# A change to a kernel

A Trainium2 kernel in Tile for eight cores. Each change is traced through the code before it is run; then its result is given, and at the end why.

## The inputs

From the reference program:

~~~python
D_MODEL = 2048
BATCH = 1
SEQ = 256
DEPTH = 1
RET_QK_DIM = 128
RET_V_DIM = 256
RET_HEADS = D_MODEL // RET_V_DIM
RET_QK_WIDTH = RET_HEADS * RET_QK_DIM
RET_WIDTH = RET_HEADS * RET_V_DIM
CHUNK = 128
DIFF_HEAD_DIM = 128
DIFF_V_DIM = 2 * DIFF_HEAD_DIM
DIFF_HEADS = D_MODEL // DIFF_V_DIM
DIFF_QK_WIDTH = DIFF_HEADS * 2 * DIFF_HEAD_DIM
DIFF_WIDTH = DIFF_HEADS * DIFF_V_DIM
Q_BLOCK = 128
ROPE_THETA = 10000.0
NORM_EPS = 1e-6
SUBLN_EPS = 1e-5
SPLIT_SIZES = (RET_QK_WIDTH, RET_QK_WIDTH, RET_WIDTH, RET_WIDTH,
               DIFF_QK_WIDTH, DIFF_QK_WIDTH, DIFF_WIDTH, DIFF_WIDTH,
               D_MODEL, D_MODEL)
SPLIT_POINTS = tuple(int(v) for v in np.cumsum(SPLIT_SIZES)[:-1])
IN_WIDTH = int(sum(SPLIT_SIZES))
kernel_name = 'hybrid_retention_diffattn_gated_block'
_drawn_inputs = setup_float32
def setup_float32(seed: int = 0) -> dict:
    key = jax.random.key(0)
    ks = jax.random.split(key, 12)
    f32 = jnp.float32
    x = jax.random.normal(ks[0], (BATCH, SEQ, D_MODEL), f32)
    norm_w = 1.0 + 0.02 * jax.random.normal(ks[1], (DEPTH, D_MODEL), f32)
    w_in = jax.random.normal(ks[2], (DEPTH, D_MODEL, IN_WIDTH), f32) * D_MODEL ** -0.5
    w_ret_up = jax.random.normal(ks[3], (DEPTH, RET_WIDTH, D_MODEL), f32) * RET_WIDTH ** -0.5
    w_diff_up = jax.random.normal(ks[4], (DEPTH, DIFF_WIDTH, D_MODEL), f32) * DIFF_WIDTH ** -0.5
    w_out = jax.random.normal(ks[5], (DEPTH, D_MODEL, D_MODEL), f32) * D_MODEL ** -0.5
    lambda_q1 = 0.1 * jax.random.normal(ks[6], (DEPTH, DIFF_HEAD_DIM), f32)
    lambda_k1 = 0.1 * jax.random.normal(ks[7], (DEPTH, DIFF_HEAD_DIM), f32)
    lambda_q2 = 0.1 * jax.random.normal(ks[8], (DEPTH, DIFF_HEAD_DIM), f32)
    lambda_k2 = 0.1 * jax.random.normal(ks[9], (DEPTH, DIFF_HEAD_DIM), f32)
    subln_w = 1.0 + 0.02 * jax.random.normal(ks[10], (DEPTH, DIFF_V_DIM), f32)
    final_norm_w = 1.0 + 0.02 * jax.random.normal(ks[11], (D_MODEL,), f32)
    return {'x': x, 'norm_w': norm_w, 'w_in': w_in, 'w_ret_up': w_ret_up,
            'w_diff_up': w_diff_up, 'w_out': w_out, 'lambda_q1': lambda_q1,
            'lambda_k1': lambda_k1, 'lambda_q2': lambda_q2, 'lambda_k2': lambda_k2,
            'subln_w': subln_w, 'final_norm_w': final_norm_w}
def setup_float32(seed=0):
    import zlib
    import numpy as np
    out = dict(_drawn_inputs(seed))
    spreads = {}
    factors = {'norm_w': 3.48,
     'lambda_q1': 30.988,
     'lambda_q2': 4.15,
     'lambda_k2': 5.648,
     'subln_w': 22.432,
     'final_norm_w': 8.457,
     'lambda_k1': 2.671}
    for name, (base, spread) in spreads.items():
        noise = np.random.default_rng([zlib.crc32(name.encode()), seed]).standard_normal(out[name].shape)
        drawn = base * np.exp(spread * noise) if base else spread * noise
        out[name] = jnp.asarray(drawn.astype(out[name].dtype))
    for name, factor in factors.items():
        out[name] = (out[name] * factor).astype(out[name].dtype)
    return out
def setup_inputs():
    return {k: jnp.asarray(v).astype(jnp.bfloat16) for k, v in setup_float32(0).items()}
~~~

## The kernel

This version passes the check below.

~~~python
import contextlib
import math
import numpy as np
import concourse.bass as bass
import concourse.tile as tile
from concourse import masks, mybir
from concourse.replica_groups import get_cc_xor_peer_info
F32 = mybir.dt.float32
BF16 = mybir.dt.bfloat16
F16 = mybir.dt.float16
ALU = mybir.AluOpType
ACT = mybir.ActivationFunctionType
AX = mybir.AxisListType
D = 2048
S = 256
P = 128
KT = 16
R8 = ("core_a", "core_b", "hbm")
GROUPS = [list(range(8))]
def input_shard_spec():
    return {
        "w_ret_up": (None, None, R8),
        "w_diff_up": (None, None, R8),
        "w_out": (None, None, R8),
    }
def _tables():
    pos = np.arange(S, dtype=np.float64)
    ret_f = np.exp(-math.log(10000.0) * np.linspace(0.0, 1.0, 64))
    rope_f = 10000.0 ** (-np.arange(0, 128, 2) / 128.0)
    tabs = np.zeros((64, 4, S), np.float32)
    for i, f in enumerate((ret_f, rope_f)):
        ang = (pos[:, None] * f[None, :]).T
        tabs[:, 2 * i] = np.cos(ang)
        tabs[:, 2 * i + 1] = np.sin(ang)
    dec = np.zeros((8, P, 256), np.float32)
    k = np.arange(P)[:, None]
    j = np.arange(S)[None, :]
    for h in range(8):
        lg = np.log1p(-np.exp2(-5.0 - h))
        dec[h] = np.where(j >= k, np.exp(lg * np.maximum(j - k, 0)), 0.0)
    return tabs.astype(np.float16), dec.astype(np.float16)
def kernel(tc: tile.TileContext, ins: dict, outs: list) -> None:
    nc = tc.nc
    with (
        tc.tile_pool(name="cst", bufs=1) as cst,
        tc.tile_pool(name="wts", bufs=1) as wts,
        tc.tile_pool(name="act", bufs=1) as act,
        tc.tile_pool(name="ps", bufs=8, space=bass.MemoryType.PSUM) as psp,
        tc.manual_schedule(),
        contextlib.ExitStack() as es,
    ):
        _body(tc, nc, ins, outs, cst, wts, act, psp, es)
def _body(tc, nc, ins, outs, cst, wts, act, psp, es):
    V, A, G, T, SY = nc.vector, nc.scalar, nc.gpsimd, nc.tensor, nc.sync
    tabs_np, dec_np = _tables()
    tabs_d = nc.inline_tensor(tabs_np, name="rot_tabs")
    dec_d = nc.inline_tensor(dec_np, name="decay_tab")
    x = ins["x"].rearrange("o (t p) d -> p (o t) d", p=P)
    w_in = ins["w_in"].rearrange("o (k p) n -> p (o k) n", p=P)
    out = outs[0].rearrange("o (t p) d -> p (o t) d", p=P)
    def bank(name, shape, dt=F32):
        return psp.tile(shape, dt, name=name, tag="bank")
    def f2k(name, shape):
        return act.tile(shape, F32, name=name, tag="f2k", bufs=8)
    zero = cst.tile([P, 512], BF16, name="zero")
    V.memset(zero[:], 0.0)
    ident = cst.tile([P, P], BF16, name="ident")
    masks.make_identity(nc, ident[:])
    xchunks = [(0, 2), (2, 4)]
    xs = {}
    def loadx(i, eng):
        a, b = xchunks[i]
        t = act.tile([P, 2, (b - a) * P], BF16, name=f"x{i}")
        eng.dma_start(out=t[:], in_=x[:, :, a * P:b * P])
        for k in range(a, b):
            xs[k] = (t, k - a)
    wd, wq, wv = {}, {}, {}
    def view(off, n, stride):
        w = n * 8
        j0, dj = off // w, stride // w
        return w_in.rearrange("p k (j c) -> p k j c", c=w)[:, :, j0:j0 + dj + 1:dj, :]
    def dma2(eng, t, src):
        if t.shape[1] == 1 or len(t.shape) == 3:
            eng.dma_start(out=t[:], in_=src)
        else:
            for j in range(2):
                eng.dma_start(out=t[:, :, j, :], in_=src[:, :, j, :])
    def w1_parts(ks, pid, alloc=True):
        a, b = ks
        n = b - a
        h256 = bass.ds(pid * 256, 256)
        qa, qb = {0: (0, 2), 1: (0, 0)}.get(a, ks)
        d = q = v = None
        if alloc:
            d = wts.tile([P, n, 2, 256], BF16, name=f"wd{a}")
            if qb > qa:
                q = wts.tile([P, qb - qa, 256], BF16, name=f"wq{a}")
            v = wts.tile([P, n, 2, 256], BF16, name=f"wv{a}")
            for i in range(n):
                wd[a + i] = (d, i)
                wv[a + i] = (v, i)
            for i in range(qb - qa):
                wq[qa + i] = (q, i)
        return (
            (d, view(6144, 256, 2048)[:, a:b, :, h256]),
            (q, w_in[:, qa:qb, 0:2048][:, :, bass.ds((pid % 2) * 1024 + (pid // 2) * 256, 256)] if qb > qa else None),
            (v, view(2048, 256, 8192)[:, a:b, :, h256]),
        )
    pid_a = A.partition_id()
    pid_v = V.partition_id()
    loadx(0, SY)
    loadx(1, SY)
    nw_raw = cst.tile([KT, P], BF16, name="nw_raw")
    G.dma_start(out=nw_raw[:], in_=ins["norm_w"].rearrange("o (k p) -> (o k) p", p=P))
    pid = SY.partition_id()
    p0, p1 = w1_parts((0, 1), pid_a), w1_parts((1, 2), pid_a)
    q0, q1 = w1_parts((0, 1), pid, False), w1_parts((1, 2), pid, False)
    dma2(A, *p0[0])
    dma2(A, *p1[0])
    x_pair = act.tile([P, 2, 2 * P], BF16, name="x_pair")
    A.dma_start(out=x_pair[:], in_=x[:, :, 512:1024][:, :, bass.ds((pid_a % 2) * 256, 256)])
    dma2(A, *p0[1])
    dma2(SY, p0[2][0], q0[2][1])
    dma2(SY, p1[2][0], q1[2][1])
    c2, c4, c8, c12 = (w1_parts(ks, pid) for ks in ((2, 4), (4, 8), (8, 12), (12, 16)))
    a2 = w1_parts((2, 4), pid_a, False)
    dma2(A, c2[0][0], a2[0][1])
    warm = cst.tile([P, 1], F32, name="warm")
    A.activation(warm[:], zero[:, 0:1], ACT.Exp)
    tabs = cst.tile([64, 4, S], F16, name="tabs")
    for i in (1, 2):
        dma2(SY, *c2[i])
    x_own = act.tile([P, 2, P], BF16, name="x_own")
    SY.dma_start(out=x_own[:], in_=x[:, :, D // 2:][:, :, bass.ds(pid * 128, 128)])
    dma2(SY, *c4[0])
    dma2(SY, *c4[2])
    dma2(SY, *c4[1])
    dma2(SY, *c8[0])
    dma2(SY, *c8[1])
    dma2(SY, *c8[2])
    dma2(SY, *c12[1])
    SY.dma_start(out=tabs[:, 0:2, :], in_=tabs_d[:, 0:2, :])
    dma2(SY, *c12[0])
    SY.dma_start(out=tabs[:, 2:4, :], in_=tabs_d[:, 2:4, :])
    for a in (0, 2):
        dma2(SY, c12[2][0][:, a:a + 2], c12[2][1][:, a:a + 2])
    h256 = bass.ds(pid * 256, 256)
    wz, wg = {}, {}
    xres = cst.tile([P, 2, 256], BF16, name="xres")
    fw = cst.tile([P, 256], BF16, name="fw")
    lam_raw = cst.tile([6, P], BF16, name="lam_raw")
    dec = cst.tile([P, 384], F16, name="dec")
    def load_z(a, n):
        t = wts.tile([P, n, 2, 256], BF16, name=f"wz{a}")
        for i in range(n):
            wz[a + i] = (t, i)
        return t, view(4096, 256, 8192)[:, a:a + n, :, h256]
    dma2(SY, *load_z(0, 4))
    dma2(SY, *load_z(4, 4))
    SY.dma_start(out=dec[:, 0:256], in_=dec_d[bass.ds(pid, 1), :, :].rearrange("o p n -> p (o n)"))
    wu = {}
    def load_up(nm, eng, halves=(0, 8)):
        if nm not in wu:
            wu[nm] = wts.tile([P, KT, 256], BF16, name=nm)
        src = ins[nm].rearrange("o (k p) n -> p (o k) n", p=P)
        for a in halves:
            eng.dma_start(out=wu[nm][:, a:a + 8, :], in_=src[:, a:a + 8, :])
    cmask = cst.tile([P, P], BF16, name="cmask")
    masks.make_causal_mask(nc, cmask[:], mask_val=-1e30)
    ones = cst.tile([P, P], F32, name="ones")
    G.memset(ones[:], 1.0)
    onesb = cst.tile([P, P], BF16, name="onesb")
    G.memset(onesb[:], 1.0)
    mhalf = cst.tile([P, 2], F32, name="mhalf")
    G.memset(mhalf[:], -0.5)
    epsf = cst.tile([P, 1], F32, name="epsf")
    G.memset(epsf[:], 1e-6)
    def rsqrt_cols(name, ss, inv_n, eps):
        m = cst.tile([P, 2], F32, name=name + "_m")
        G.tensor_scalar(m[:], ss[:], inv_n, eps, ALU.mult, ALU.add)
        r = cst.tile([P, 2], F32, name=name)
        G.tensor_tensor(r[:], m[:], mhalf[:], ALU.pow)
        return r
    o_ret = act.tile([P, 8, 2, S], BF16, name="o_ret")
    o_diff = act.tile([P, 8, 2, S], BF16, name="o_diff")
    ms = [[act.tile([P, 8, P], BF16, name=f"m_{hf}{cb}") for cb in range(2)] for hf in range(2)]
    h_all = [act.tile([P, 8, 128], F32, name=f"h_{i}") for i in range(2)]
    ss_all = [act.tile([P, 8, n], F32, name=f"ss_{i}") for i, n in ((0, 2), (1, 3))]
    xg = act.tile([P, 8, P + 4], F32, name="xg")
    xq = act.tile([P, 2, 2, P], F32, name="xq")
    rg = act.tile([P, S], BF16, name="rg")
    shared = [t[:] for t in (xg, xq, rg, o_ret, o_diff, *ms[0], *ms[1], *h_all, *ss_all)]
    cc = es.enter_context(tc.collective(replica_groups=GROUPS, shared_outs=shared, sems=12))
    def gather(i, dst, src, pat, wait=()):
        cc.remote_dma_broadcast_einops(dst[:], src[:], remote_sem=cc.sems[i], repeat=pat)
        if wait is not None:
            got = wait or (dst,)
            cc.wait_inc(cc.sems[i], 16 * len(got), acquire=[t[:] for t in got])
    p_dq = bank("p_dq", [P, 2, S])
    p_dk = bank("p_dk", [P, 2, S])
    p_rqk = bank("p_rqk", [P, 2, S])
    p_v = [bank(f"p_v{rt}", [P, 512]) for rt in range(2)]
    for i in range(4):
        pb = (p_dq, p_dk, p_rqk)[i % 3]
        T.matmul(pb[:].rearrange("p a s -> p (a s)"), zero[:, 0:P], zero[:], start=True, stop=i < 1)
    nwp = bank("nwp", [P, KT], BF16)
    nw = cst.tile([P, KT], F32, name="nw")
    ident2 = cst.tile([P, P], BF16, name="ident2")
    V.tensor_scalar(ident2[:], ident[:], 2.0, None, ALU.mult)
    xT = {}
    pt = {}
    ssp = cst.tile([P, 2, 2], F32, name="ssp")
    def squares(c):
        a, b = xchunks[c]
        for rt in range(2):
            junk = act.tile([P, 512], BF16, name="junk", bufs=2)
            A.activation(junk[:, 0:(b - a) * P], xs[a][0][:, rt, :], ACT.Square, accum_out=ssp[:, rt, c:c + 1])
    def transposes(c):
        a, b = xchunks[c]
        p = bank(f"xt{c}", [P, b - a, S], BF16)
        xt = xs[a][0]
        for i in range(b - a):
            for rt in range(2):
                T.transpose(p[:, i, rt * P:(rt + 1) * P], xt[:, rt, i * P:(i + 1) * P], ident[:])
        if c == 0:
            T.transpose(nwp[:], nw_raw[:], ident[:KT, :KT])
            V.tensor_copy(nw[:], nwp[:])
        for i in range(b - a):
            kt = a + i
            t = act.tile([P, S], BF16, name=f"xT{kt}")
            V.tensor_scalar(t[:], p[:, i, :], nw[:, kt:kt + 1], None, ALU.mult)
            xT[kt] = t
        squares(c)
    xo = act.tile([P, P + 4], F32, name="xo")
    par = pid_v % 2
    def swap(dst, src, si, parity):
        for arm in tc.SwitchCoreId([mybir.EngineType.Pool]):
            peer = get_cc_xor_peer_info(arm.logical, 1, node_id_4=arm.node_id_4)
            at = arm.logical % 2 if parity else slice(None)
            cc.remote_dma(dst[:, at], src[:, at], remote_sem=cc.sems[si], pid=peer.peer_pid,
                          routing_id=peer.peer_routing_id, dma_engine_mask=peer.peer_dma_mask)
        cc.wait_inc(cc.sems[si], 16, acquire=[dst[:]])
    def pair_block():
        p = bank("p_pair", [P, 2, S], BF16)
        for i in range(2):
            for rt in range(2):
                T.transpose(p[:, i, rt * P:(rt + 1) * P], x_pair[:, rt, i * P:(i + 1) * P], ident[:])
        nwq = cst.tile([P, 2], F32, name="nwq")
        V.tensor_copy(nwq[:].unsqueeze(1), nw[:, 4:8].rearrange("p (h k) -> p h k", k=2)[:, bass.ds(par, 1), :])
        for i in range(2):
            V.tensor_scalar(xq[:, bass.ds(par, 1), i, :].bitcast(BF16), p[:, i:i + 1, :], nwq[:, i:i + 1], None, ALU.mult)
        swap(xq, xq, 11, True)
        for i in range(4):
            xT[4 + i] = xq[:, i // 2, i % 2, :].bitcast(BF16)
        for rt in range(2):
            junk = act.tile([P, 512], BF16, name="junk", bufs=2)
            A.activation(junk[:, 0:256], x_pair[:, rt, :], ACT.Square, scale=0.5, accum_out=xo[:, P + 2 + rt:P + 3 + rt])
    def own_block():
        p = bank("p_own", [P, S], BF16)
        for rt in range(2):
            T.transpose(p[:, rt * P:(rt + 1) * P], x_own[:, rt, :], ident[:])
        nwo = cst.tile([P, 1], F32, name="nwo")
        V.tensor_copy(nwo[:], nw[:, 8:][:, bass.ds(pid_v, 1)])
        for rt in range(2):
            junk = act.tile([P, 512], BF16, name="junk", bufs=2)
            A.activation(junk[:, 0:P], x_own[:, rt, :], ACT.Square,
                         accum_out=xo[:, P + rt:P + rt + 1])
        V.tensor_scalar(xo[:, 0:P].bitcast(BF16), p[:, 0:S], nwo[:], None, ALU.mult)
        gather(9, xg, xo, "R p c -> S p R c")
        for i in range(8):
            xT[8 + i] = xg[:, i, 0:P].bitcast(BF16)
    def pass_qk(pb, sel, kts):
        for j in range(2):
            for kt in kts:
                if sel is None:
                    q, i = wq[kt]
                    w = q[:, i, j * P:(j + 1) * P]
                else:
                    d, i = wd[kt]
                    w = d[:, i, sel, j * P:(j + 1) * P]
                T.matmul(pb[:, j, :], w, xT[kt][:], start=False, stop=kt == KT - 1 and j == 1)
    def pass_v(kts, between=None):
        for rt in range(2):
            if rt and between:
                between()
            for kt in kts:
                v, i = wv[kt]
                T.matmul(p_v[rt][:], xT[kt][:, rt * P:(rt + 1) * P], v[:, i, :, :].rearrange("p j c -> p (j c)"),
                         start=kt == 0, stop=kt == KT - 1)
    def pass1(a, b):
        pass_qk(p_dq, 0, range(a, b))
        pass_qk(p_dk, 1, range(a, b))
        pass_qk(p_rqk, None, range(a, b))
        pass_v(range(a, b))
    transposes(0)
    transposes(1)
    pass_qk(p_dq, 0, range(0, 2))
    pass_qk(p_dk, 1, range(0, 2))
    pair_block()
    pass_qk(p_rqk, None, range(0, 2))
    pass_v(range(0, 2))
    pass_qk(p_dq, 0, range(2, 4))
    pass_qk(p_dk, 1, range(2, 4))
    pass_qk(p_rqk, None, range(2, 4))
    pass_v(range(2, 4), own_block)
    pass_qk(p_dq, 0, range(4, 8))
    pass_qk(p_dk, 1, range(4, 8))
    pass_v(range(4, 8))
    pass_qk(p_rqk, None, range(4, 8))
    pass_qk(p_dq, 0, range(8, 12))
    for i, nl in enumerate(("lambda_q1", "lambda_k1", "lambda_q2", "lambda_k2")):
        A.dma_start(out=lam_raw[i:i + 1, :], in_=ins[nl][0:1, :])
    A.dma_start(out=lam_raw[4:6, :], in_=ins["subln_w"].rearrange("o (e p) -> (o e) p", p=P))
    pass_qk(p_dk, 1, range(8, 12))
    ss = cst.tile([P, 2], F32, name="ss")
    ssl = cst.tile([P, 2], F32, name="ssl")
    V.tensor_reduce(ssl[:], ssp[:], AX.X, ALU.add)
    V.tensor_reduce(ss[:], xg[:, :, P:P + 4].rearrange("p r (k t) -> p t r k", k=2), AX.XY, ALU.add)
    V.tensor_tensor(ss[:], ss[:], ssl[:], ALU.add)
    r = rsqrt_cols("r", ss, 1.0 / D, 1e-6)
    rhi = cst.tile([P, 2], BF16, name="rhi")
    V.tensor_copy(rhi[:], r[:])
    rlo = cst.tile([P, 2], F32, name="rlo")
    V.tensor_tensor(rlo[:], r[:], rhi[:], ALU.subtract)
    dgs = act.tile([P, 2, 2, P], BF16, name="dgs")
    for i, src in enumerate((r, rlo)):
        for rt in range(2):
            V.tensor_scalar(dgs[:, i, rt, :], ident[:], src[:, rt:rt + 1], None, ALU.mult)
    hr = cst.tile([P, 2], F32, name="hr")
    V.tensor_scalar(hr[:], r[:], 0.5, None, ALU.mult)
    pass_qk(p_rqk, None, range(8, 12))
    def row_bcast():
        rb_ps = bank("rb_ps", [P, S])
        for i in range(2):
            T.matmul(rb_ps[:], onesb[:], dgs[:, i, :, :].rearrange("p t c -> p (t c)"), start=i == 0, stop=i == 1)
        A.copy(rb[:], rb_ps[:])
        for i, E in ((0, V), (2, G)):
            for q in (0, 64):
                E.tensor_tensor(tabr[q:q + 64, i:i + 2, :], tabs[:, i:i + 2, :],
                                rb[0:64].unsqueeze(1).broadcast_to([64, 2, S]), ALU.mult)
    rb = cst.tile([P, S], F32, name="rb")
    tabr = cst.tile([P, 4, S], F32, name="tabr")
    lp = bank("lp", [P, 6], BF16)
    T.transpose(lp[:], lam_raw[:], ident[:6, :6])
    lt = cst.tile([P, 6], F32, name="lt")
    V.tensor_copy(lt[:], lp[:])
    lj = cst.tile([P, 2], F32, name="lj")
    V.tensor_tensor(lj[:], lt[:, 0:4:2], lt[:, 1:4:2], ALU.mult)
    pass_v(range(8, 12), row_bcast)
    pass_qk(p_rqk, None, range(12, 16))
    ls = bank("ls", [P, 2])
    T.matmul(ls[:], ones[:], lj[:], start=True, stop=True)
    le = cst.tile([P, 2], F32, name="le")
    A.activation(le[:], ls[:], ACT.Exp)
    nlam = cst.tile([P, 1], F32, name="nlam")
    pass_qk(p_dq, 0, range(12, 16))
    pass_qk(p_dk, 1, range(12, 16))
    pass_v(range(12, 14))
    pass_v(range(14, 16))
    def rotary(name, pb, ti, swap):
        cos = tabr[:, ti:ti + 1, :].broadcast_to([P, 2, S])
        sin = tabr[:, ti + 1:ti + 2, :].broadcast_to([P, 2, S])
        t1 = f2k(name + "_t1", [P, 2, S])
        t2 = f2k(name + "_t2", [P, 2, S])
        if swap:
            sw = f2k(name + "_sw", [P, 2, S])
            A.activation(sw[0:64], pb[64:128], ACT.Copy, scale=-1.0)
            A.activation(sw[64:128], pb[0:64], ACT.Copy)
        else:
            V.scalar_tensor_tensor(t2[0:64], pb[64:128], -1.0, sin[64:128], ALU.mult, ALU.mult)
            V.tensor_tensor(t2[64:128], pb[0:64], sin[0:64], ALU.mult)
        V.tensor_tensor(t1[:], pb[:], cos, ALU.mult)
        if swap:
            V.tensor_tensor(t2[:], sw[:], sin, ALU.mult)
        return t1, t2
    def rotated(name, ts, E):
        o = act.tile([P, 2, S], BF16, name=name)
        E.tensor_tensor(o[:], ts[0][:], ts[1][:], ALU.add)
        return o
    p_z = [bank(f"p_z{rt}", [P, 512]) for rt in range(2)]
    def zproj(n0, n1):
        for n in range(n0, n1):
            ha, m = divmod(n, KT)
            rt, i8 = divmod(m, 8)
            kt = ha * 8 + i8
            w, i = wz[kt]
            T.matmul(p_z[rt][:], xT[kt][:, rt * P:(rt + 1) * P], w[:, i, :, :].rearrange("p j c -> p (j c)"),
                     start=kt == 0, stop=kt == KT - 1)
    p_g = {}
    def gproj(n0, n1):
        for n in range(n0, n1):
            b, m = divmod(n, 2 * KT)
            cb, kt = divmod(m, KT)
            if n % (2 * KT) == 0:
                p_g[b] = bank(f"p_g{b}", [P, 2, S])
            w, i = wg[kt]
            T.matmul(p_g[b][:, cb, :], w[:, i, b, cb * P:(cb + 1) * P], xT[kt][:], start=kt == 0, stop=kt == KT - 1)
    if True:
        rt1, rt2 = rotary("rqk", p_rqk, 0, False)
        rsend = act.tile([P, S], BF16, name="rsend")
        rqk = act.tile([P, 2, S], BF16, name="rqk")
        own, other = bass.ds(par, 1), bass.ds(1 - par, 1)
        V.tensor_tensor(rsend[:].unsqueeze(1), rt1[:, other, :], rt2[:, other, :], ALU.add)
        swap(rg, rsend, 10, False)
        t, src = load_z(8, 8)
        V.memset(t[:, 0, 0, 0:1], 0.0)
        V.tensor_tensor(rqk[:, own, :], rt1[:, own, :], rt2[:, own, :], ALU.add)
        dma2(SY, t, src)
        vg = view(14336, 256, 2048)[:, :, :, h256]
        gt = [wts.tile([P, 8, 2, 256], BF16, name=f"wg{a}") for a in (0, 8)]
        for b in range(2):
            for n, t in enumerate(gt):
                SY.dma_start(out=t[:, :, b, :], in_=vg[:, n * 8:n * 8 + 8, b, :])
                for i in range(8):
                    wg[n * 8 + i] = (t, i)
        load_up("w_ret_up", SY)
        load_up("w_diff_up", SY, (0,))
        dq = rotated("dq", rotary("dq", p_dq, 2, True), G)
        G.tensor_copy(dec[:, 256:384], dec[:, 0:128])
        dk = rotated("dk", rotary("dk", p_dk, 2, True), V)
        vv = []
        for rt in range(2):
            t = act.tile([P, 512], BF16, name=f"v{rt}")
            A.activation(t[:], p_v[rt][:], ACT.Copy, scale=r[:, rt:rt + 1])
            vv.append(t)
        V.tensor_copy(rqk[:, other, :], rg[:].unsqueeze(1))
        zproj(0, 7)
        V.tensor_tensor(nlam[:], le[:, 1:2], le[:, 0:1], ALU.subtract)
        V.tensor_scalar(nlam[:], nlam[:], -0.2, None, ALU.add)
        scale = 128.0 ** -0.5
        sds = []
        for qb in range(2):
            n = 128 * (qb + 1)
            sd = bank(f"s_d{qb}", [P, 2, n])
            for c in range(2):
                T.matmul(sd[:, c, :], dq[:, c, qb * P:(qb + 1) * P], dk[:, c, 0:n], start=True, stop=True)
            sds.append(sd)
        s_ret = bank("s_ret", [P, 384])
        T.matmul(s_ret[:, 0:256], rqk[:, 1, 0:128], rqk[:, 0, :], start=True, stop=True)
        T.matmul(s_ret[:, 256:384], rqk[:, 1, 128:256], rqk[:, 0, 128:256], start=True, stop=True)
        attn = act.tile([P, 384], BF16, name="attn")
        soft = []
        for qb in range(2):
            sd = sds[qb]
            n = 128 * (qb + 1)
            V.tensor_tensor(sd[:, :, n - P:n], sd[:, :, n - P:n], cmask[:].unsqueeze(1).broadcast_to([P, 2, P]), ALU.add)
            mx = cst.tile([P, 2], F32, name=f"mx{qb}")
            V.tensor_reduce(mx[:], sd[:], AX.X, ALU.max)
            nb = cst.tile([P, 2], F32, name=f"nb{qb}")
            V.tensor_scalar(nb[:], mx[:], -scale, None, ALU.mult)
            pe = act.tile([P, 2, 128 * (qb + 1)], BF16, name=f"pe{qb}")
            sm = cst.tile([P, 2], F32, name=f"sm{qb}")
            for c in range(2):
                A.activation(pe[:, c, :], sd[:, c, :], ACT.Exp, bias=nb[:, c:c + 1], scale=scale,
                             accum_out=sm[:, c:c + 1])
            soft.append((pe, sm))
        pT_ret = act.tile([P, 384], BF16, name="pT_ret")
        V.scalar_tensor_tensor(pT_ret[:], s_ret[:], scale, dec[:], ALU.mult, ALU.mult)
        zproj(7, 18)
        for qb in range(2):
            n = 128 * (qb + 1)
            pe, sm = soft[qb]
            rc = cst.tile([P, 2], F32, name=f"rc{qb}")
            V.reciprocal(rc[:], sm[:])
            rl = cst.tile([P, 1], F32, name=f"rl{qb}")
            V.tensor_tensor(rl[:], rc[:, 1:2], nlam[:], ALU.mult)
            t1 = act.tile([P, n], F32, name=f"at{qb}")
            V.tensor_scalar(t1[:], pe[:, 1, :], rl[:], None, ALU.mult)
            a0 = 128 * qb
            V.scalar_tensor_tensor(attn[:, a0:a0 + n], pe[:, 0, :], rc[:, 0:1], t1[:], ALU.mult, ALU.add)
        def head_out(nm, pT, vcol):
            o_ps = bank(nm + "_o", [P, 2, 256])
            vs = [vv[rt][:, vcol:vcol + 256] for rt in range(2)]
            T.matmul(o_ps[:, 0, :], pT[:, 0:128], vs[0], start=True, stop=True)
            T.matmul(o_ps[:, 1, :], pT[:, 128:256], vs[0], start=True, stop=False)
            T.matmul(o_ps[:, 1, :], pT[:, 256:384], vs[1], start=False, stop=True)
            return o_ps
        def head_stat(nm, o_ps, eps, gain):
            so = cst.tile([P, 2], F32, name=nm + "_so")
            for qb in range(2):
                junk = act.tile([P, 256], BF16, name="junk2", bufs=2)
                A.activation(junk[:], o_ps[:, qb, :], ACT.Square, accum_out=so[:, qb:qb + 1])
            rs = rsqrt_cols(nm + "_rs", so, 1.0 / 256, eps)
            sc = cst.tile([P, 2], F32, name=nm + "_sc")
            return sc, rs, gain
        def head_scale(sc, rs, gain):
            V.scalar_tensor_tensor(sc[:], rs[:], gain, hr[:], ALU.mult, ALU.mult)
            return sc
        def head_gate(ogs, qb, o_ps, sc, zz):
            og = act.tile([P, 256], BF16, name="og", bufs=4)
            V.scalar_tensor_tensor(og[:], o_ps[:, qb, :], sc[:, qb:qb + 1], zz[qb], ALU.mult, ALU.mult)
            ogs.append(og)
        def head_send(nm, ogs, dst, si, wt=None):
            oT_ps = bank(nm + "_oT", [P, 2, S], BF16)
            for qb in range(2):
                for eb in range(2):
                    T.transpose(oT_ps[:, eb, qb * P:(qb + 1) * P], ogs[qb][:, eb * P:(eb + 1) * P], ident[:])
            oT = act.tile([P, 2, S], BF16, name=nm + "_oTs")
            if wt is None:
                A.copy(oT[:], oT_ps[:])
            else:
                for eb in range(2):
                    A.activation(oT[:, eb, :], oT_ps[:, eb, :], ACT.Copy, scale=wt[:, eb:eb + 1])
            gather(si, dst, oT, "R p e s -> S p R e s")
        o_r = head_out("hr", pT_ret, 0)
        sc_r = head_stat("hr", o_r, 1e-6, 1.0)
        zproj(18, 24)
        at_ps = bank("at_ps", [P, 384], BF16)
        for b in range(3):
            T.transpose(at_ps[:, b * P:(b + 1) * P], attn[:, b * P:(b + 1) * P], ident[:])
        pT_diff = act.tile([P, 384], BF16, name="pT_diff")
        A.copy(pT_diff[:], at_ps[:])
        zproj(24, 27)
        o_d = head_out("hd", pT_diff, 256)
        sc_d = head_stat("hd", o_d, 1e-5, 0.8)
        zproj(27, 32)
        zr, zd, og_r, og_d = [], [], [], []
        for rt in range(2):
            th = f2k("th", [P, 512])
            A.activation(th[:], p_z[rt][:], ACT.Tanh, scale=hr[:, rt:rt + 1])
            zz = act.tile([P, 512], BF16, name=f"zz{rt}")
            V.scalar_tensor_tensor(zz[:], th[:], 1.0, p_z[rt][:], ALU.add, ALU.mult)
            zr.append(zz[:, 0:256])
            zd.append(zz[:, 256:512])
            if rt == 0:
                sc_r = head_scale(*sc_r)
            head_gate(og_r, rt, o_r, sc_r, zr)
        sc_d = head_scale(*sc_d)
        for rt in range(2):
            head_gate(og_d, rt, o_d, sc_d, zd)
        gproj(0, 21)
        head_send("hr", og_r, o_ret, 0)
        gproj(21, 27)
        head_send("hd", og_d, o_diff, 1, lt[:, 4:6])
        G.memset(wu["w_diff_up"][:, 8, 0:1], 0.0)
        load_up("w_diff_up", SY, (8,))
        SY.dma_start(out=xres[:], in_=x[:, :, h256])
        SY.dma_start(out=fw[:], in_=ins["final_norm_w"][h256].unsqueeze(0).broadcast_to([P, 256]))
        load_up("w_out", SY)
        gproj(27, 32)
        tg = []
        def gate(b):
            gr = f2k(f"gr{b}", [P, 2, S])
            V.tensor_tensor(gr[:], p_g[b][:], rb[:].unsqueeze(1).broadcast_to([P, 2, S]), ALU.mult)
            t = act.tile([P, 2, S], F32, name=f"tg{b}")
            A.activation(t[:], gr[:], ACT.Tanh, scale=0.5)
            tg.append(t)
        gate(0)
        gproj(32, 64)
        gate(1)
        A.activation(warm[:], epsf[:], ACT.Sqrt)
        u_ret = bank("u_ret", [P, 2, S])
        u_d = [[bank(f"u_d{hf}{cb}", [P, P]) for cb in range(2)] for hf in range(2)]
        def up_ret(cb, rows):
            for kt in range(KT):
                T.matmul(u_ret[:, cb, rows], wu["w_ret_up"][:, kt, cb * P:(cb + 1) * P],
                         o_ret[:, kt // 2, kt % 2, rows], start=kt == 0, stop=kt == KT - 1)
        def up_diff(hf, cb):
            rows = slice(hf * P, (hf + 1) * P)
            for kt in range(KT):
                T.matmul(u_d[hf][cb][:], wu["w_diff_up"][:, kt, cb * P:(cb + 1) * P],
                         o_diff[:, kt // 2, kt % 2, rows], start=kt == 0, stop=kt == KT - 1)
        m1 = f2k("m1", [P, 2, S])
        def mix_ret(cbs, rows):
            V.scalar_tensor_tensor(m1[:, cbs, rows], tg[0][:, cbs, rows], 1.0, u_ret[:, cbs, rows], ALU.add, ALU.mult)
        def mix(hf, cb):
            rows = slice(hf * P, (hf + 1) * P)
            m2 = act.tile([P, P], F32, name=f"m2{hf}{cb}")
            V.scalar_tensor_tensor(m2[:], tg[1][:, cb, rows], 1.0, u_d[hf][cb][:], ALU.add, ALU.mult)
            mx = act.tile([P, P], BF16, name=f"mix{hf}{cb}")
            V.tensor_tensor(mx[:], m2[:], m1[:, cb, rows], ALU.add)
            gather(MSEM[hf][cb], ms[hf][cb], mx, "R p s -> S p R s", () if hf else ms[hf] if cb else None)
        MSEM = [[2, 2], [3, 4]]
        r0, r1, full = slice(0, P), slice(P, S), slice(0, S)
        up_ret(0, full)
        up_ret(1, r0)
        mix_ret(slice(0, 2), r0)
        for cb in range(2):
            up_diff(0, cb)
            mix(0, cb)
        up_ret(1, r1)
        mix_ret(slice(0, 2), r1)
        for cb in range(2):
            up_diff(1, cb)
            mix(1, cb)
        hps = {}
        def residual(hf, i):
            c0, n = pieces[hf][i]
            hps[hf, c0] = bank(f"hp{hf}{c0}", [P, n])
            if on_pe(hf, i):
                T.matmul(hps[hf, c0][:], ident2[:], xres[:, hf, c0:c0 + n], start=True, stop=False)
        pieces = [[(0, 128), (128, 128)], [(0, 128), (128, 64), (192, 64)]]
        hq = [cst.tile([P, len(p)], F32, name=f"hq{i}") for i, p in enumerate(pieces)]
        on_pe = lambda hf, i: hf == 1
        ssem = [5, 6]
        dsem = [7, 8]
        def out_part(hf, i, between=None):
            c0, n = pieces[hf][i]
            hp = hps[hf, c0]
            cols = slice(c0, c0 + n)
            for k in range(KT):
                kt, w = 2 * (k % 8) + k // 8, ms[hf][k // 8][:, k % 8, :]
                T.matmul(hp[:], w, wu["w_out"][:, kt, cols], start=k == 0 and not on_pe(hf, i), stop=k == KT - 1)
            hs = act.tile([P, n // 2], F32, name=f"hs{hf}{c0}")
            junk = act.tile([P, 256], BF16, name="junk3", bufs=2)
            last = i == len(pieces[hf]) - 1
            hv, half = hp, 0.5
            if not on_pe(hf, i):
                hv, half = act.tile([P, n], F32, name=f"hv{hf}{c0}"), 1.0
                V.scalar_tensor_tensor(hv[:], hp[:], 0.5, xres[:, hf, cols], ALU.mult, ALU.add)
            def square():
                A.activation(junk[:, 0:n], hv[:], ACT.Square, scale=half, accum_out=hq[hf][:, i:i + 1])
                if last:
                    send(ssem[hf], ss_all[hf][:], hq[hf][:])
            if last:
                square()
                if between:
                    between()
            V.scalar_tensor_tensor(hs[:].bitcast(BF16), hv[:], half, fw[:, cols], ALU.mult, ALU.mult)
            send(dsem[hf], h_all[hf][:, :, c0 // 2:(c0 + n) // 2], hs[:], False)
            if last:
                cc.wait_inc(cc.sems[dsem[hf]], 16 * (i + 1), acquire=[h_all[hf][:]])
            if not last:
                square()
                if between:
                    between()
        def send(si, dst, src, wait=True):
            cc.remote_dma_broadcast_einops(dst, src, remote_sem=cc.sems[si], repeat="R p c -> S p R c")
            if wait:
                cc.wait_inc(cc.sems[si], 16, acquire=[dst])
        def rms_a(nm, sums):
            fs = cst.tile([P, 1], F32, name="fs" + nm)
            V.tensor_reduce(fs[:], sums, AX.XY, ALU.add)
            fm = cst.tile([P, 1], F32, name="fm" + nm)
            A.activation(fm[:], fs[:], ACT.Sqrt, scale=1.0 / D, bias=epsf[:])
            return fs, fm
        def rms_b(nm, fm):
            fr = cst.tile([P, 1], F32, name="fr" + nm)
            V.reciprocal(fr[:], fm[:])
            return fr
        def scale_piece(hf, fr, a, b, eng):
            hv = h_all[hf][:, a:b, :].bitcast(BF16)
            dst = out[:, hf, :].rearrange("p (r c) -> p r c", c=256)[:, a:b, :]
            V.tensor_scalar(hv, hv, fr[:], None, ALU.mult)
            eng.dma_start(out=dst, in_=hv)
        st = {}
        def stat0():
            st["fm"] = rms_a("0", ss_all[0][:])[1]
        def scale0():
            st["fr"] = rms_b("0", st["fm"])
            scale_piece(0, st["fr"], 0, 3, SY)
        for hf in range(2):
            for i in range(len(pieces[hf])):
                residual(hf, i)
        out_part(0, 0)
        out_part(0, 1)
        out_part(1, 0, stat0)
        out_part(1, 1)
        out_part(1, 2, scale0)
        scale_piece(0, st["fr"], 3, 8, SY)
        fs1, fm1 = rms_a("1", ss_all[1][:])
        fr1 = rms_b("1", fm1)
        scale_piece(1, fr1, 0, 2, SY)
        scale_piece(1, fr1, 2, 4, A)
        scale_piece(1, fr1, 4, 6, SY)
        scale_piece(1, fr1, 6, 8, A)
~~~

## The check

Each version is built for the chip and then run in the instruction-level simulator with its race detector on. The run must end, and the outputs must be finite and agree with the reference within bounds. A version can fail by a data race, a semaphore race, a deadlock, NaN or inf, wrong values, a read of memory that it has not written, or a refusal by the build. The simulator fills memory that was never written with NaN and refuses most reads of bytes that still belong to an earlier tile. Tile gives a tile its slot at its first write; tiles of one tag take their slots in the order in which the code first writes them, while other ready work may be reordered; a deadlock over slots is found when the kernel is built.

## Change 1, to the kernel above

~~~diff
--- before.py
+++ after.py
@@ -185,7 +185,7 @@
     o_diff = act.tile([P, 8, 2, S], BF16, name="o_diff")
     ms = [[act.tile([P, 8, P], BF16, name=f"m_{hf}{cb}") for cb in range(2)] for hf in range(2)]
     h_all = [act.tile([P, 8, 128], F32, name=f"h_{i}") for i in range(2)]
-    ss_all = [act.tile([P, 8, n], F32, name=f"ss_{i}") for i, n in ((0, 2), (1, 3))]
+    ss_all = [act.tile([P, 8, n], F32, name=f"ss_{i}") for i, n in ((0, 4), (1, 3))]
     xg = act.tile([P, 8, P + 4], F32, name="xg")
     xq = act.tile([P, 2, 2, P], F32, name="xq")
     rg = act.tile([P, S], BF16, name="rg")
@@ -589,8 +589,9 @@
             hps[hf, c0] = bank(f"hp{hf}{c0}", [P, n])
             if on_pe(hf, i):
                 T.matmul(hps[hf, c0][:], ident2[:], xres[:, hf, c0:c0 + n], start=True, stop=False)
-        pieces = [[(0, 128), (128, 128)], [(0, 128), (128, 64), (192, 64)]]
-        hq = [cst.tile([P, len(p)], F32, name=f"hq{i}") for i, p in enumerate(pieces)]
+        pieces = [[(0, 128), (128, 64), (192, 64)], [(0, 128), (128, 64), (192, 64)]]
+        hq = [cst.tile([P, n], F32, name=f"hq{i}") for i, n in enumerate((4, 3))]
+        G.memset(hq[0][:], 0.0)
         on_pe = lambda hf, i: hf == 1
         ssem = [5, 6]
         dsem = [7, 8]
@@ -654,8 +655,8 @@
                 residual(hf, i)
         out_part(0, 0)
         out_part(0, 1)
-        out_part(1, 0, stat0)
-        out_part(1, 1)
+        out_part(1, 0)
+        out_part(1, 1, stat0)
         out_part(1, 2, scale0)
         scale_piece(0, st["fr"], 3, 8, SY)
         fs1, fm1 = rms_a("1", ss_all[1][:])
~~~

### Trace

1. The diff, hunk by hunk.
 - `ss_all[0]` grows from `[P, 8, 2]` to `[P, 8, 4]` F32. It is a shared tile, and `ss_all[1]` stays `[P, 8, 3]`.
 - `pieces[0]` becomes three pieces: (0,128), (128,64), (192,64). `hq[0]` becomes `[P, 4]`, `hq[1]` stays `[P, 3]`, and `G.memset(hq[0][:], 0.0)` is added.
 - `stat0` moves from the `between` argument of `out_part(1, 0)` to that of `out_part(1, 1)`. The calls `out_part(0, 0)` and `out_part(0, 1)` stay as context lines.

2. Shapes. `send(ssem[hf], ss_all[hf][:], hq[hf][:])` uses "R p c -> S p R c", so source `[P, 4]` fits destination `[P, 8, 4]`. For half 1 the source `[P, 3]` fits `[P, 8, 3]`. Growth is 64 bytes per partition in `ss_all[0]` and 8 in `hq[0]`, which is small.

3. The memset. GpSimd writes SBUF, which is legal. The ScalarE accumulators then write columns `i:i + 1` of `hq[0]`, overlapping the memset across engines, and Tile tracks that write-after-write. Column 3 would stay 0.0 and add nothing to the sum, so the padding is harmless by itself.

4. PSUM. The `residual` loop calls `bank` for 3 + 3 tiles of tag "bank" with 8 slots. For half 0, `on_pe` is false, so nothing is written there; the first write is the matmul in `out_part`. Does `hps[0, 192]` ever get one? Only `out_part(0, 2)` would write it. A tile that is never written takes no slot, so this costs no bank by the stated rule. The question of that call carries on.

5. The calls after the change are, in order: `out_part(0, 0)`, `out_part(0, 1)`, `out_part(1, 0)`, `out_part(1, 1, stat0)`, `out_part(1, 2, scale0)`. Does another printed line call piece 2 of half 0? The hunk headers move from 654 to 655, and that single line is the one added in the second hunk, so nothing is hidden between. `out_part(0, 2)` is never called.

6. Half 0 by hand, with `last = i == len(pieces[hf]) - 1`, now `i == 2`.
 - i = 0: columns 0..127, `last` false. `hs` goes to `h_all[0][:, :, 0:64]` on sem 7, then `square()` writes `hq[0][:, 0:1]`. No wait.
 - i = 1: columns 128..191, `last` false. `hs` goes to `h_all[0][:, :, 64:96]` on sem 7, then `square()` writes `hq[0][:, 1:2]`. No wait.
 - i = 2 does not run, so `send(ssem[0], ss_all[0][:], hq[0][:])` never runs and neither does `cc.wait_inc(cc.sems[7], 16 * 3, ...)`. Semaphore 5 is neither raised nor waited on, and semaphore 7 is raised with no waiter. No wait is left hanging, so this is not a deadlock.

7. Half 1: i = 0 and i = 1 send on sem 8, i = 2 sends `hq[1]` on sem 6 and waits 48 on sem 8. Three sends of 16 meet 48, so this half is intact.

8. `stat0`, run inside `out_part(1, 1)` after its square, does `V.tensor_reduce(fs[:], sums, AX.XY, ALU.add)` on `ss_all[0][:]`. Who writes those bytes? The only writer in the text is the `send` in `square()` under `last` with hf = 0, from every core. All eight cores run the same program, so no peer writes them either. The tile appears in `shared_outs`, but no printed line gives it contents. All 32 floats per partition are therefore read while never written, on every schedule.

9. What follows: under the simulator's NaN fill, `fm`, `fr` and then `h_all[0]` would be NaN. `scale_piece(0, ...)` also reads `h_all[0]` columns 96..127, never written, and columns 0..95 with no wait on sem 7, so remote writes there are unordered with the read. That race is a second fault, met later in `scale0`, which runs in `out_part(1, 2)`. The reduce in `stat0` precedes it, because `fr` depends on `fm`.

10. Weighing. The missing piece leaves one certain fault first: the reduction reads `ss_all[0]`, which nothing writes. NaN would be its consequence if the read itself were not refused, and the unordered `h_all[0]` read comes after it. Whether the builder already refuses a read of a shared tile with no acquire is not shown by the printed lines. The forecast is a read of unwritten memory at `stat0`.

Verdict before the run: it reads memory that it has not written, or goes out of bounds (chance of passing: 2 in 100).

### Result

The version read memory that it had not written, or went out of bounds.

~~~text
concourse.bass_interp.WorkerFailure: Worker process crashed during simulation: 1 (exit code 1), 2 (exit code 1), 3 (exit code 1), 4 (exit code 1), 5 (exit code 1), 6 (exit code 1), 7 (exit code 1), 8 (exit code 1)
Worker 1 raised RuntimeError: Attempt to read data for sbuf tensor ss_0_212 (id: 51) accessed memory that's uninitialized
(The other workers' errors are in this exception's `raised`, and on stderr.)
~~~

## Trying a fix

Steps 5, 6 and 8 found this fault. `ss_0_212` in the message of worker 1 is `ss_all[0]`, filled only by the send of piece 2 of half 0, which is never called. The repair must supply `out_part(0, 2)`, before half 1, so that `stat0` follows its send.

~~~diff
--- before.py
+++ after.py
@@ -656,4 +656,5 @@
         out_part(0, 0)
         out_part(0, 1)
+        out_part(0, 2)
         out_part(1, 0)
         out_part(1, 1, stat0)
~~~

The call sends all four columns of `hq[0]`, the last one zero, and declares 16 on semaphore 5. Three data sends meet the 48 on semaphore 7, as half 1 already does on semaphore 8. The `hp` tiles written become six against eight banks, and the `hv` bytes of half 0 total the same as before the change. A hidden ordering fault in the extra send is the remaining risk, and a small one. Chance of passing: 93 in 100.

The patched version passed the check.

The run confirms the call in the simulator (the patched version was not run on a chip). It cures the fault: the sums of half 0 are sent and its last 64 columns are computed. It adds no further wait by hand and gives up no part of the change. The fourth column of `hq[0]`, its memset and the moved `stat0` were tested only together. The code shows no other place to mend.

## Why change 1 failed

The rule comes from the check's text: memory must be written before it is read. In the kernel before the change, the two-entry `pieces[0]` made i = 1 the last piece, so the same two calls sent the sums and declared the wait on sem 7.

A chip would be harmed too, by the code: the norm would come from stale bytes, and 64 of each core's 256 output columns for half 0 would never be computed (not run).

The trace in hindsight. The forecast was right, and by the true cause; steps 5, 6 and 8 decide it and hold. The recount agrees: 32 floats, 64 and 8 bytes of growth, `h_all[0]` columns 96..127 unwritten, 48 on sem 8.

Step 10 left open whether the builder refuses first; the message shows a failure during simulation. Step 9's second fault, `h_all[0]` read with no declared wait on sem 7, was not reached in that run. The patched version lacks it, because `out_part(0, 2)` writes the missing columns and announces 48 with `acquire=[h_all[hf][:]]`.

To carry over. When a list of pieces grows and a final-piece test such as `i == len(pieces[hf]) - 1` guards a send and a wait, check that the hand-written calls reach the new last index, and list what the guarded block alone writes.
